# A change to a kernel

A Trainium2 kernel in raw Bass. Each change is traced through the code before it is run; then its result is given, and at the end why.

## The inputs

From the reference program:

~~~python
D_MODEL = 1024
BATCH = 1
SEQ = 512
DEPTH = 1
LRU_WIDTH = 512
LRU_BLOCKS = 8
LRU_BLOCK_DIM = LRU_WIDTH // LRU_BLOCKS
LRU_CONV = 4
LRU_C = 8.0
N_HEADS = 8
HEAD_DIM = 64
ATT_WIDTH = N_HEADS * HEAD_DIM
MIX_WIDTH = LRU_WIDTH + ATT_WIDTH
IN_WIDTH = 2 * LRU_WIDTH + 3 * ATT_WIDTH
MOBA_BLOCK = 256
MOBA_TOPK = 3
Q_CHUNK = 32
D_FF = 3072
FFN_CONV = 3
PLE_DIM = 256
EPS = 1e-6
NEG = -1e30
kernel_name = "hymba_rglru_moba_convffn_ple"
_drawn_inputs = setup_inputs
def setup_inputs(seed: int = 0) -> dict:
    key = jax.random.key(seed)
    ks = jax.random.split(key, 24)
    f32 = jnp.float32
    def nrm(k, shape, scale):
        return jax.random.normal(k, shape, f32) * scale
    def gain(k, shape):
        return 1.0 + 0.05 * jax.random.normal(k, shape, f32)
    u = jax.random.uniform(ks[9], (DEPTH, LRU_WIDTH), f32, 0.9, 0.999)
    a0 = u ** (1.0 / LRU_C)
    lru_lambda = jnp.log(a0) - jnp.log1p(-a0)
    return {
        "x": nrm(ks[0], (BATCH, SEQ, D_MODEL), 1.0),
        "p": nrm(ks[1], (DEPTH, BATCH, SEQ, PLE_DIM), 1.0),
        "ln_mix": gain(ks[2], (DEPTH, D_MODEL)),
        "w_in": nrm(ks[3], (DEPTH, D_MODEL, IN_WIDTH), D_MODEL ** -0.5),
        "conv_w": nrm(ks[4], (DEPTH, LRU_CONV, LRU_WIDTH), LRU_CONV ** -0.5),
        "conv_b": nrm(ks[5], (DEPTH, LRU_WIDTH), 0.01),
        "gate_a_w": nrm(ks[6], (DEPTH, LRU_BLOCKS, LRU_BLOCK_DIM, LRU_BLOCK_DIM), LRU_BLOCK_DIM ** -0.5),
        "gate_a_b": nrm(ks[7], (DEPTH, LRU_WIDTH), 0.01),
        "gate_x_w": nrm(ks[8], (DEPTH, LRU_BLOCKS, LRU_BLOCK_DIM, LRU_BLOCK_DIM), LRU_BLOCK_DIM ** -0.5),
        "gate_x_b": nrm(ks[10], (DEPTH, LRU_WIDTH), 0.01),
        "lru_lambda": lru_lambda,
        "q_gain": gain(ks[11], (DEPTH, HEAD_DIM)),
        "k_gain": gain(ks[12], (DEPTH, HEAD_DIM)),
        "w_out": nrm(ks[13], (DEPTH, MIX_WIDTH, D_MODEL), MIX_WIDTH ** -0.5),
        "ln_ffn": gain(ks[14], (DEPTH, D_MODEL)),
        "w_up": nrm(ks[15], (DEPTH, D_MODEL, 2 * D_FF), D_MODEL ** -0.5),
        "ffn_conv_w": nrm(ks[16], (DEPTH, FFN_CONV, D_FF), FFN_CONV ** -0.5),
        "ffn_conv_b": nrm(ks[17], (DEPTH, D_FF), 0.01),
        "w_down": nrm(ks[18], (DEPTH, D_FF, D_MODEL), D_FF ** -0.5),
        "ln_ple": gain(ks[19], (DEPTH, D_MODEL)),
        "w_ple_gate": nrm(ks[20], (DEPTH, D_MODEL, D_MODEL), D_MODEL ** -0.5),
        "w_ple_proj": nrm(ks[21], (DEPTH, PLE_DIM, D_MODEL), PLE_DIM ** -0.5),
    }
def setup_inputs(seed=0):
    import zlib
    import numpy as np
    out = dict(_drawn_inputs(seed))
    spreads = {}
    factors = {'gate_a_b': 64.0,
     'gate_x_b': 60.922,
     'q_gain': 6.474,
     'k_gain': 7.162,
     'ffn_conv_b': 8.0,
     'ln_ple': 7.356,
     'conv_b': 2.798}
    for name, (base, spread) in spreads.items():
        noise = np.random.default_rng([zlib.crc32(name.encode()), seed]).standard_normal(out[name].shape)
        drawn = base * np.exp(spread * noise) if base else spread * noise
        out[name] = __import__('jax').numpy.asarray(drawn.astype(out[name].dtype))
    for name, factor in factors.items():
        out[name] = (out[name] * factor).astype(out[name].dtype)
    return out
~~~

## The kernel

This version passes the check below. Parts that the changes do not touch are left out, as marked.

~~~python
from contextlib import ExitStack
import concourse.bass as bass
from concourse import mybir
F32 = mybir.dt.float32
F32R = mybir.dt.float32r
I32 = mybir.dt.int32
ALU = mybir.AluOpType
ACT = mybir.ActivationFunctionType
AX = mybir.AxisListType
P = 128
T = 512
TT = T // P
D = 1024
KD = D // P
LRU = 512
LT = LRU // P
HEADS = 8
DH = 64
PAIRS = HEADS // 2
FF = 3072
FT = FF // P
# ... lines 22 to 24 left out
RING = 4
CW = 1024
KB = 1024
C_XL = 0
C_GL = C_XL + LT
C_Q = C_GL + LT
C_K = C_Q + 4
C_V = C_K + 4
# ... lines 33 to 40 stand in the diff
V_LN_MIX, V_CONV_W, V_CONV_B, V_BA, V_BX, V_LAM = 0, 8, 24, 28, 32, 40
V_LN_FFN, V_LN_PLE, V_QG, V_KG, NA = 44, 52, 60, 61, 62
V_FCW, V_FCB, NB = NA, NA + 3 * FT, 4 * FT
NV = NA + NB
# ... lines 45 to 53 left out
    for half, tiles in enumerate(halves):
# ... lines 55 to 60 left out
STEPS = 2 * PAIRS
V_ORDER = (0, 1, 2, 3)
TURNED = [(0, 0, 512, (0,)), (512, 1, 512, (1, 3)), (1024, 2, 256, (2,))]
PV_BANK = 7
TEND = 0
FILL_BANK = [2, 3, 7, 3, 3, 3, 3, 3]
OA_BANK = [3, 4, 5, 6, 0, 1, 2, 7]
# ... lines 68 to 73 stand in the diff
    with ExitStack() as ctx:
        arena = 203 * KB
        base = [nc.sbuf_base + 31 & ~31]
        def at(name, shape, offset, dt=F32):
            return nc.alloc_sbuf_tensor_at(name, shape, dt, offset=base[0] + offset)
        def sem(name):
            return ctx.enter_context(nc.semaphore(name))
        raw = [at(f"raw{s}", [P, CW], 4 * KB * s) for s in range(RING)]
        whi = [at(f"whi{s}", [P, CW], 4 * KB * (4 + s), F32R) for s in range(RING)]
        wlo = [at(f"wlo{s}", [P, CW], 4 * KB * (8 + s), F32R) for s in range(RING)]
        res = at("res", [P, KD, T], 48 * KB)
        uhi = at("uhi", [P, KD, T], 64 * KB, F32R)
        ulo = at("ulo", [P, KD, T], 80 * KB, F32R)
        BIG = 96 * KB
# ... lines 88 to 100 left out
        qT = [at("qThi", [P, PAIRS, T], BIG + 76 * KB, F32R), at("qTlo", [P, PAIRS, T], 207 * KB, F32R)]
        kT = [at(f"kT{p}", [P, 2, T], off * KB, F32R) for p, off in enumerate((180, 184, 96, 100))]
        k_more = [None] + [at(f"k_more{p}", [P, 2, T], off * KB, F32R) for p, off in ((1, 188), (2, 215), (3, 192))]
        q_spare = [None, k_more[1][:, 0, :], k_more[1][:, 1, :], k_more[2][:, 0, :]]
        gw = at("gw", [P, LT, P], BIG + 92 * KB)
        gwlo = at("gwlo", [P, LT, P], BIG + 92 * KB, F32R)
# ... lines 107 to 119 stand in the diff
        acc = at("acc", [P, T], 202 * KB)
        C0 = 204 * KB
        ident = at("ident", [P, P], C0)
        ones = at("ones", [P, P], C0 + 512)
        ones_r = at("ones_r", [P, P], C0 + 2560, F32R)
        vec = at("vec", [P, NV], C0 + 1024)
# ... lines 126 to 130 left out
        diag_hi, diag_lo = at("diag_hi", [P, T], TMP + 6 * KB, F32R), at("diag_lo", [P, T], TMP + 4 * KB, F32R)
        acc_hi, acc_lo = at("acc_hi", [P, T], TMP, F32R), at("acc_lo", [P, T], TMP + 2 * KB, F32R)
        rstd_hi = at("rstd_hi", [P, TT], C0 + 1728, F32R)
        lead = at("lead", [P, KD + 2 * P], TMP + 6 * KB)
# ... lines 135 to 142 stand in the diff
        lam4 = vec[:, V_LAM:V_LAM + LT]
        spe4 = at("spe4", [P, LT], C0 + 2304)
        hb12 = at("hb12", [P, 3 * LT], C0 + 2336)
        assert C0 + 2560 + 512 <= 207 * KB and base[0] + 219 * KB <= nc.sbuf_usable_end
        def parts(st):
# ... lines 148 to 154 stand in the diff
        w_hi, w_lo = sem("w_hi"), sem("w_lo")
        chunk_done = sem("chunk_done")
        x_in = [sem(f"x_in{j}") for j in range(TT)]
        vec_in, gw_in, p_in = sem("vec_in"), sem("gw_in"), sem("p_in")
        half_in = [sem(f"half_in{k}") for k in range(KD + 1)]
        half_hi, half_lo, xl_done = sem("half_hi"), sem("half_lo"), sem("xl_done")
        wg_ok = sem("wg_ok")
        ident_ok, dist_ok, pool_step = sem("ident_ok"), sem("dist_ok"), sem("pool_step")
        sp_step, sp_ok = sem("sp_step"), sem("sp_ok")
        exp_lam, exp_ok_lru, row_sq = sem("exp_lam"), sem("exp_ok_lru"), sem("row_sq")
        u_hi, u_lo = sem("u_hi"), sem("u_lo")
# ... lines 166 to 172 left out
        den_ok, lru_step, y_ok, y_hi, y_lo = (sem(n) for n in ("den_ok", "lru_step", "y_ok", "y_hi", "y_lo"))
# ... lines 174 to 179 left out
        low_ok = sem("low_ok")
        v_rows, s_mid, v_hi, v_lo, qg_ok = sem("v_rows"), sem("s_mid"), sem("v_hi"), sem("v_lo"), sem("qg_ok")
        s_done, logit_ok, exp_ok, rinv_ok, prob_ok, top_ok = (
            sem(n) for n in ("s_done", "logit_ok", "exp_ok", "rinv_ok", "prob_ok", "top_ok"))
        pt_done, prT_hi, prT_lo, pv_done = (sem(n) for n in ("pt_done", "prT_hi", "prT_lo", "pv_done"))
        pv_moved, att_ok, att_hi, att_lo = (sem(n) for n in ("pv_moved", "att_ok", "att_hi", "att_lo"))
        half_done = sem("half_done")
# ... lines 187 to 194 stand in the diff
        block = ctx.enter_context(nc.Block())
        @block.sync
        def _(sp):
# ... lines 198 to 203 stand in the diff
            def load_slab(k):
                sp.dma_start(res[:, k, :], x_t[:, k, :]).then_inc(slab_in[k], 16)
            def load_x(j):
                sp.dma_start(xtok[:, j, :], x[j * P:(j + 1) * P, :]).then_inc(x_in[j], 16)
            def load_half(k):
                half_cols = slice((k % 2) * LRU, (k % 2 + 1) * LRU)
                sp.dma_start(raw[k // 2][:, half_cols], weights[(k // 2) * P:(k // 2 + 1) * P, half_cols]).then_inc(half_in[k], 16)
# ... lines 211 to 257 left out
            def key_twice(p):
                sp.wait_ge(k_out[p - 1], 32)
                sp.dma_start(kT[p][lower, :, :].bitcast(F32), kT[p][upper, :, :].bitcast(F32)).then_inc(k_two[p - 1], 16)
# ... lines 261 to 263 left out
            load(C_OA + 1, (C_OA + 1) % RING)
            key_out(3)
            key_twice(2)
# ... lines 267 to 279 stand in the diff
            sp.wait_ge(fin_ok, KD)
            sp.dma_start(out[:, KD - 1, T // 2:T], fin[:, KD - 1, T // 2:T]).then_inc(out_done, 16)
            sp.wait_ge(out_done, 16 * (KD + 1))
        @block.gpsimd
        def _(pool):
# ... lines 285 to 290 left out
            pool.wait_ge(pool_step, 2)
            nc.gpsimd.tensor_copy(dist[:, :], iota[:, :]).then_inc(pool_step, 1)
            pool.wait_ge(pool_step, 3)
# ... lines 294 to 300 stand in the diff
            for n in range(KD + 1):
                k = max(n - 1, 0)
                w = slice(n * 2 * P if n else P, (n + 1) * 2 * P) if n < 2 else slice((k % 2) * LRU, (k % 2 + 1) * LRU)
                pool.wait_ge(half_hi, n + 1)
                nc.gpsimd.tensor_tensor(wlo[k // 2][:, w], raw[k // 2][:, w] if n else lead[:, KD + P:KD + 2 * P],
                                        whi[k // 2][:, w].bitcast(F32), ALU.subtract).then_inc(half_lo, 1)
# ... lines 307 to 328 left out
            pool.wait_ge(prob_ok, 10)
            both_parts(C_OA + 2, 2)
            att_split(1)
# ... lines 332 to 341 stand in the diff
            nc.gpsimd.tensor_tensor(fin[:, KD - 1, left], sg[:, KD - 1, left], res[:, KD - 1, left], ALU.add).then_inc(left_out, 1)
        @block.scalar
        def _(act):
            act.dma_start(lead[:, :], lead_in[:, :]).then_inc(half_in[0], 16)
            def hi_part(c, s, use_done=True):
                act.wait_ge(raw_in[s], (c - s) * (16 // RING) if not isinstance(c, int) else 16 * (c // RING))
                if use_done:
                    act.wait_ge(chunk_done, c - (RING - 1))
                nc.scalar.activation(whi[s][:, :], raw[s][:, :], ACT.Copy).then_inc(w_hi, 1)
# ... lines 351 to 355 left out
            def norm_x(c):
                act.wait_ge(slab_in[c], 16)
                nc.scalar.activation(uhi[:, c, :], res[:, c, :], ACT.Copy,
                                     scale=lead[:, c:c + 1]).then_inc(u_hi, 1)
# ... lines 360 to 382 left out
            for j in range(TT):
                nc.scalar.activation(diag_hi[:, j * P:(j + 1) * P], ident[:, :], ACT.Copy,
                                     scale=rstd_hi[:, j:j + 1].bitcast(F32)).then_inc(diag_ok, 1)
# ... lines 386 to 389 left out
            def tap(m):
                act.wait_ge(xs_ok, m + 1)
                nc.scalar.activation(bank[m][:, :], lq[:, m, :], ACT.Identity,
                                     bias=vec[:, V_CONV_B + m:V_CONV_B + m + 1],
                                     scale=vec[:, V_CONV_W + 3 * LT + m:V_CONV_W + 3 * LT + m + 1]).then_inc(tap_ok, 1)
# ... lines 395 to 492 left out
            for n, j in enumerate(V_ORDER):
# ... lines 494 to 497 left out
                nc.scalar.activation(vs[:, j, :, 0:DH], bank[j][:, :].rearrange("p (h d) -> p h d", d=DH), ACT.Copy,
                                     scale=rstd1[:, j:j + 1]).then_inc(v_hi, 1)
# ... lines 500 to 531 left out
            def norm_hi(m):
                act.wait_ge(res_add, m + 1)
                nc.scalar.activation(uhi[:, m, :], res[:, m, :], ACT.Copy,
                                     scale=vec[:, m + V_LN_FFN:m + V_LN_FFN + 1]).then_inc(u_hi, 1)
# ... lines 536 to 547 left out
                square(m)
            hi_part(C_UP + RING, 0)
            hi_part(C_UP + RING + 1, 1)
# ... lines 551 to 590 stand in the diff
                else:
                    act.wait_ge(chunk_done, C_PP + 1)
                nc.scalar.activation(pp[:, t, :], mbank[t][:, :], ACT.Copy).then_inc(pp_ok, 1)
# ... lines 594 to 610 left out
        def _(dve):
# ... lines 612 to 861 left out
            def split_sum(n):
                dve.wait_ge(acc_ok, n * KD)
                V.tensor_copy(acc_hi[:, :], acc[:, :]).then_inc(acc_split, 1)
                dve.wait_ge(acc_split, 2 * n - 1)
                V.tensor_tensor(acc_lo[:, :], acc[:, :], acc_hi[:, :].bitcast(F32), ALU.subtract).then_inc(acc_split, 1)
            split_sum(1)
            dve.wait_ge(sos_done, 1)
            V.tensor_scalar(rbc[:, :], mbank[7][:, :], 1.0 / D, EPS, ALU.mult, ALU.add).then_inc(ms_ok, 1)
# ... lines 870 to 918 stand in the diff
            dve.wait_ge(std_ok, 3)
            V.reciprocal(rbc[:, :], rbc[:, :]).then_inc(rbc_ok, 1)
            dve.wait_ge(rbc_ok, 3)
            def scale_gate(m, c):
                V.tensor_tensor(sg[:, m, c], mbank[m][:, c], rbc[:, c], ALU.mult).then_inc(gate_ok, 1)
# ... lines 924 to 944 left out
            V.tensor_tensor(sg[:, KD - 1, halves[0]], sg[:, KD - 1, halves[0]], mbank[3][:, 0:T // 2], ALU.mult).then_inc(mul_ok, 1)
            dve.wait_ge(last_done, 2)
            finish(KD, KD - 1, halves[1], mbank[4][:, 0:T // 2])
# ... lines 948 to 959 stand in the diff
                    w = slice((w0 + k) * P, (w0 + k + 1) * P)
                    last = three(o, whi[s][:, w], wlo[s][:, w], vhi[:, k0 + k, :], vlo[:, k0 + k, :],
                                 start and k == 0, stop and k == n_k - 1)
                if done:
                    last.then_inc(chunk_done, 1)
            def tokens(c, s, o, vhi, vlo, k0, start, stop, rows=None, between=None):
                pe.wait_ge(w_lo, c - (RING - 1))
                for j in range(TT):
                    for k in range(2):
                        t, w = slice(j * P, (j + 1) * P), slice(k * T, (k + 1) * T)
                        last = three(o[j][:, :], vhi[:, k0 + k, t], vlo[:, k0 + k, t], whi[s][:, w], wlo[s][:, w],
# ... lines 971 to 977 left out
            def x_lru(k):
                s = k // 2
                w = [slice((k % 2) * LRU + m * P, (k % 2) * LRU + (m + 1) * P) for m in range(LT)]
                first = 0
                if k == 0:
# ... lines 983 to 985 left out
                    first = 1
# ... lines 987 to 996 left out
                for m in range(first, LT):
                    if k == 0 and m == 2:
                        pe.wait_ge(half_lo, 2)
                    last = mm(bank[m][:, :], wlo[s][:, w[m]], uhi[:, k, :], start=False, stop=False)
                if k % 2:
                    last.then_inc(chunk_done, 1)
            def x_lru_last(m):
                for k in (KD - 2, KD - 1):
# ... lines 1005 to 1008 left out
                    last = three(bank[m][:, :], whi[3][:, w], wlo[3][:, w], uhi[:, k, :], ulo[:, k, :], False, k == KD - 1)
# ... lines 1010 to 1143 left out
            def out_att(s, tiles):
                pe.wait_ge(w_lo, C_OA + s - (RING - 1))
                for k, half in sorted(((k, half) for k in tiles for half in range(2)), key=lambda o: (o[0] // 2, o[1])):
# ... lines 1147 to 1151 left out
                    last = three(bank[OA_BANK[2 * s + half]][:, :], whi[s][:, w], wlo[s][:, w],
# ... lines 1153 to 1192 left out
            def channel_sum(k):
                if k == 4:
                    pe.wait_ge(acc_split, 2)
                    mm(mbank[7][:, :], ones_r[:, :], acc_hi[:, :], start=True, stop=False)
                    mm(mbank[7][:, :], ones_r[:, :], acc_lo[:, :], start=False, stop=True).then_inc(sos_done, 1)
            for s in range(2, 4):
                channels(C_UP + s, s, mbank[s][:, :], uhi, ulo, 0, KD, True, True,
                         before=channel_sum if s == 3 else None)
            for s in range(4):
# ... lines 1202 to 1230 stand in the diff
            def gate_first(k):
                pe.wait_ge(u_lo, 2 * KD + k + 1)
            def channel_sum_3(k):
                if k == 0:
                    pe.wait_ge(acc_split, 4)
                    mm(mbank[7][:, :], ones_r[:, :], acc_hi[:, :], start=True, stop=False)
                    mm(mbank[7][:, :], ones_r[:, :], acc_lo[:, :], start=False, stop=True).then_inc(sos_done, 1)
# ... lines 1238 to 1246 stand in the diff
            pe.wait_ge(ms_ok, 3)
            channels(C_PG + KD - 1, (C_PG + KD - 1) % RING, mbank[KD - 1][:, :], uhi, ulo, 0, KD, True, True)
            for half in range(2):
                pe.wait_ge(gate_ok, TT + half)
                project(C_PQ % RING, TT - 1, mbank[TT - 1 + half][:, 0:T // 2],
                        slice(half * (T // 2), (half + 1) * (T // 2))).then_inc(last_done, 1)
def kernel(**inputs):
# ... lines 1254 to 1258 left out
    def chunk(w, r0, nk, c0, width):
        return w[r0:r0 + nk * P, c0:c0 + width].reshape(nk, P, width).transpose(1, 0, 2).reshape(P, nk * width)
    def columns(v):
        return v.reshape(-1, P).T
    w_in, w_out, w_up, w_down, w_pp, w_pg = (a[n] for n in ("w_in", "w_out", "w_up", "w_down", "w_ple_proj", "w_ple_gate"))
    chunks = [chunk(w_in, 2 * s * P, 2, 0, LRU) for s in range(LT)]
# ... lines 1265 to 1272 stand in the diff
    vectors = [columns(a["ln_mix"]), columns(a["conv_w"]), columns(a["conv_b"]), columns(a["gate_a_b"]), np.concatenate([a["gate_x_b"].reshape(2 * LT, DH).T] * 2),
               columns(a["lru_lambda"]), columns(a["ln_ffn"]), columns(a["ln_ple"]),
               np.concatenate([a["q_gain"]] * 2)[:, None], np.concatenate([a["k_gain"]] * 2)[:, None],
               columns(a["ffn_conv_w"]), columns(a["ffn_conv_b"])]
    gates = np.zeros((P, LT, P), np.float32)
    for b in range(2 * LT):
        e, m = b % 2, b // 2
        pair = (a["gate_a_w"][b], a["gate_x_w"][b])
# ... lines 1281 to 1285 left out
    for name, v in packed.items():
        v = np.ascontiguousarray(v)
        arrays[f"in_{name}"] = v
        args.append(nc.dram_tensor(f"in_{name}", list(v.shape), mybir.dt.from_np(v.dtype), kind="ExternalInput").ap())
# ... lines 1290 to 1293 left out
~~~

## The check

Each version is built for the chip and then run in the instruction-level simulator with its race detector on. The run must end, and the outputs must be finite and agree with the reference within bounds. A version can fail by a data race, a semaphore race, a deadlock, NaN or inf, wrong values, a read of memory that it has not written, or a refusal by the build. The simulator fills memory that was never written with NaN and refuses most reads of bytes that still belong to an earlier tile.

## Change 1, to the kernel above

~~~diff
--- before.py
+++ after.py
@@ -33,8 +33,10 @@
 C_OL = C_V + 4
 C_OA = C_OL + 4
 C_UP = C_OA + 4
-C_DN = C_UP + 2 * FT
-C_PP = C_DN + 3 * KD
+PHASES = 3
+PH_CHUNKS = 2 * FT // PHASES + KD
+PH_PAIRS = FT // PHASES // 2
+C_PP = C_UP + PHASES * PH_CHUNKS
 C_PG = C_PP + 1
 C_PQ = C_PG + KD
 N_CHUNKS = C_PQ + 1
@@ -68,6 +70,20 @@
 S_OFF = {3: 0, 2: 512, 0: 896, 1: 1024}
 PT_OFF = {0: 0, 1: 512, 3: 896, 2: 1024}
 S_COLS = 1280
+DOWN = [(0, 0), (1, 0), (0, 1), (1, 1), (2, 0), (2, 1), (3, 0), (3, 1)]
+HALF = T // 2
+B11, B22, T6, T7, T4, T3, T1 = range(7)
+def up_chunk(f, half):
+    return C_UP + f // 8 * PH_CHUNKS + f % 8 * 2 + half
+def down_chunk(n):
+    return C_UP + n // KD * PH_CHUNKS + 16 + n % KD
+def down_index(c):
+    ph, i = divmod(c - C_UP, PH_CHUNKS)
+    return ph * KD + i - 16 if 0 <= ph < PHASES and i >= 16 else None
+def whole_count(c):
+    if c < C_UP:
+        return c - (RING - 1)
+    return c - (RING - 1) - KD * min((c - C_UP) // PH_CHUNKS, PHASES)
 def slope(h):
     return 2.0 ** (-8.0 * (h + 1) / HEADS)
 def build(nc, x, x_t, p_t, lead_in, weights, vectors, gates, out):
@@ -107,13 +123,18 @@
         gwhi = at("gwhi", [P, LT, P], BIG + 56 * KB, F32R)
         xchi = at("xchi", [P, 2, T], BIG + 84 * KB, F32R)
         xclo = at("xclo", [P, 2, T], BIG + 88 * KB, F32R)
-        acthi = at("acthi", [P, FT, T], BIG, F32R)
-        actlo = at("actlo", [P, FT, T], BIG + 48 * KB, F32R)
+        ahi = at("ahi", [P, PH_PAIRS, 7, HALF], BIG, F32R)
+        alo = at("alo", [P, PH_PAIRS, 7, HALF], BIG + 28 * KB, F32R)
+        xhi = [at(f"xhi{s}", [P, 3 * HALF], BIG + (56 + 3 * s) * KB, F32R) for s in range(RING)]
+        xlo = [at(f"xlo{s}", [P, 3 * HALF], BIG + (68 + 3 * s) * KB, F32R) for s in range(RING)]
+        ws = [at(f"ws{b}", [P, 5, HALF], off * KB) for b, off in enumerate((176, 181, 186, 212))]
         pp = at("pp", [P, KD - TT, T], BIG + 16 * KB)
         sg = at("sg", [P, KD, T], BIG + 32 * KB)
         fin = at("fin", [P, KD, T], BIG + 48 * KB)
         TMP = 192 * KB
         tmp = at("tmp", [P, 4, T], TMP)
+        yq = tmp[:, 2:4, :].rearrange("p t (h w) -> p (t h) w", w=HALF)
+        ts = at("ts", [P, 5, HALF], 207 * KB)
         iota = at("iota", [P, T], TMP, I32)
         rbc = at("rbc", [P, T], 200 * KB)
         dist = at("dist", [P, T], 202 * KB)
@@ -135,8 +156,8 @@
         wg = at("wg", [P, P], 211 * KB)
         junk = [at("junk0", [P, D], TMP + 2 * KB), at("junk1", [P, D], 207 * KB)]
         ptok = at("ptok", [P, 2, T], 207 * KB)
-        pThi = at("pThi", [P, 2, T], 211 * KB, F32R)
-        pTlo = at("pTlo", [P, 2, T], 215 * KB, F32R)
+        pThi = at("pThi", [P, 2, T], 176 * KB, F32R)
+        pTlo = at("pTlo", [P, 2, T], 181 * KB, F32R)
         ss1, rstd1 = (small[:, 4 * i:4 * i + 4] for i in range(2))
         rstd_lo = small[:, 12:16]
         z4, az4, e4, w4, s4, q4, h4 = (small[:, 16 + 4 * i:20 + 4 * i] for i in range(7))
@@ -148,7 +169,10 @@
             return score_tiles(st)
         def parts_upto(st):
             return sum(len(parts(i)) for i in range(st))
-        bank = [ctx.enter_context(nc.psum_tensor(f"bank{i}", [P, 512], F32)) for i in range(8)]
+        psum = ctx.enter_context(nc.psum_tensor("psum", [P, 8 * 512], F32))
+        bank = [psum[:, 512 * i:512 * (i + 1)] for i in range(8)]
+        cell = psum[:, :].rearrange("p (b w) -> p b w", w=HALF)
+        SETS = ((0, 1, 3, 4), (5, 6, 7, 2))
         mbank = [bank[i] for i in (3, 4, 0, 1, 2, 5, 6, 7)]
         slab_in = [sem(f"slab_in{k}") for k in range(KD)]
         raw_in = [sem(f"raw_in{s}") for s in range(RING)]
@@ -187,8 +211,10 @@
         part_ok = sem("part_ok")
         res_add = sem("res_add")
         sqr, acc_ok, sos_done = sem("sqr"), sem("acc_ok"), sem("sos_done")
-        g_out, f_tap, f_conv, f_gelu, v_out, f_prod, act_hi, act_lo = (
-            sem(n) for n in ("g_out", "f_tap", "f_conv", "f_gelu", "v_out", "f_prod", "act_hi", "act_lo"))
+        g_out, f_tap, f_conv, f_gelu, v_out, f_prod, t_ok, act_hi, act_lo = (
+            sem(n) for n in ("g_out", "f_tap", "f_conv", "f_gelu", "v_out", "f_prod", "t_ok", "act_hi", "act_lo"))
+        w_sum, s1_ok, d_hi, d_lo, d_step = (sem(n) for n in ("w_sum", "s1_ok", "d_hi", "d_lo", "d_step"))
+        x_low = [sem(f"x_low{s}") for s in range(RING)]
         p_hi, p_lo, pp_done, pp_ok = (sem(n) for n in ("p_hi", "p_lo", "pp_done", "pp_ok"))
         last_done, left_out = sem("last_done"), sem("left_out")
         gate_ok, sig_ok, mul_ok, fin_ok, out_done = (sem(n) for n in ("gate_ok", "sig_ok", "mul_ok", "fin_ok", "out_done"))
@@ -198,6 +224,11 @@
             def load(c, s):
                 if isinstance(c, int) and c < 2 * RING:
                     sp.wait_ge(half_lo, 2 * (c - RING) + 3)
+                elif isinstance(c, int) and down_index(c - RING) is not None:
+                    sp.wait_ge(d_lo, 2 * (down_index(c - RING) + 1))
+                    sp.wait_ge(w_sum, 2 * (down_index(c - RING) + 1))
+                elif isinstance(c, int):
+                    sp.wait_ge(w_lo, whole_count(c - RING))
                 else:
                     sp.wait_ge(w_lo, c - (2 * RING - 1))
                 sp.dma_start(raw[s][:, :], weights[bass.ds(c * P, P), :]).then_inc(raw_in[s], 16)
@@ -267,13 +298,11 @@
             load(C_OA + 2, (C_OA + 2) % RING)
             key_twice(3)
             load(C_OA + 3, (C_OA + 3) % RING)
-            sp.wait_ge(s_done, 2 * STEPS)
-            sp.dma_start(ptok[:, :, :], p_t[:, :, :]).then_inc(p_in, 16)
-            with sp.Fori(C_UP // RING, N_CHUNKS // RING) as i:
-                for s in range(RING):
-                    load(i * RING + s, s)
-            for c in range(N_CHUNKS // RING * RING, N_CHUNKS):
+            for c in range(C_UP, N_CHUNKS):
                 load(c, c % RING)
+                if c == C_PP + 1:
+                    sp.wait_ge(act_lo, 2 * PHASES * PH_PAIRS)
+                    sp.dma_start(ptok[:, :, :], p_t[:, :, :]).then_inc(p_in, 16)
             for m in range(KD - 1):
                 sp.wait_ge(fin_ok, m + 1)
                 sp.dma_start(out[:, m, :], fin[:, m, :]).then_inc(out_done, 16)
@@ -294,7 +323,7 @@
             nc.gpsimd.affine_select(out=dist[:, :], in_=dist[:, :], compare_op=ALU.is_ge, fill=NEG, base=T - P,
                                     pattern=[[-1, T]], channel_multiplier=1).then_inc(dist_ok, 1)
             def lo_part(c, s):
-                pool.wait_ge(w_hi, c - (RING - 1))
+                pool.wait_ge(w_hi, whole_count(c) if isinstance(c, int) else c - (RING - 1))
                 nc.gpsimd.tensor_tensor(wlo[s][:, 0:CW // 2], raw[s][:, 0:CW // 2], whi[s][:, 0:CW // 2].bitcast(F32), ALU.subtract)
                 nc.gpsimd.tensor_tensor(wlo[s][:, CW // 2:CW], raw[s][:, CW // 2:CW], whi[s][:, CW // 2:CW].bitcast(F32),
                                         ALU.subtract).then_inc(w_lo, 1)
@@ -332,10 +361,34 @@
             pool.wait_ge(prob_ok, 14)
             both_parts(C_OA + 3, 3)
             att_split(2)
-            with pool.Fori(C_UP // RING, N_CHUNKS // RING) as i:
-                for s in range(RING):
-                    lo_part(s + i * RING, s)
-            for c in range(N_CHUNKS // RING * RING, N_CHUNKS):
+            def first_sum(n):
+                c = down_chunk(n)
+                s, quarter = c % RING, raw[c % RING][:, :].rearrange("p (b w) -> p b w", w=HALF)
+                pool.wait_ge(raw_in[s], 16 * (c // RING))
+                if n >= RING:
+                    pool.wait_ge(x_low[n % RING], 16 * (n // RING))
+                nc.gpsimd.tensor_tensor(ws[n % RING][:, 4, :], quarter[:, 2, :], quarter[:, 3, :], ALU.add).then_inc(s1_ok, 1)
+            def down_low(n):
+                s = down_chunk(n) % RING
+                pool.wait_ge(d_hi, 4 * n + 1)
+                nc.gpsimd.tensor_tensor(wlo[s][:, 0:CW // 2], raw[s][:, CW // 2:CW], whi[s][:, 0:CW // 2].bitcast(F32),
+                                        ALU.subtract).then_inc(d_lo, 1)
+                pool.wait_ge(d_hi, 4 * n + 2)
+                nc.gpsimd.tensor_tensor(wlo[s][:, CW // 2:CW], ws[n % RING][:, 0:2, :].rearrange("p b w -> p (b w)"),
+                                        whi[s][:, CW // 2:CW].bitcast(F32), ALU.subtract).then_inc(d_lo, 1)
+                pool.wait_ge(d_hi, 4 * n + 4)
+                pool.dma_start(xlo[s][:, :], ws[n % RING][:, 2:5, :].rearrange("p b w -> p (b w)"), accum_op=ALU.add).then_inc(x_low[s], 16)
+            for ph in range(PHASES):
+                for i in range(16):
+                    if i == 14:
+                        first_sum(KD * ph)
+                    c = C_UP + ph * PH_CHUNKS + i
+                    lo_part(c, c % RING)
+                for i in range(KD):
+                    if i < KD - 1:
+                        first_sum(KD * ph + i + 1)
+                    down_low(KD * ph + i)
+            for c in range(C_PP, N_CHUNKS):
                 lo_part(c, c % RING)
             left = slice(0, T // 2)
             pool.wait_ge(mul_ok, KD)
@@ -551,40 +604,80 @@
             hi_part(C_UP + RING + 2, 2)
             act.wait_ge(ms_ok, 2)
             nc.scalar.activation(rbc[:, :], rbc[:, :], ACT.Sqrt).then_inc(std_ok, 1)
-            def mlp(it, early=False):
-                for t in range(2):
-                    f = it * 2 + t
-                    c = it * 4 + (C_UP + 2 * t)
-                    if not early:
-                        hi_part(c + RING, 2 * t)
-                    act.wait_ge(g_out, f + 1)
-                    nc.scalar.activation(tmp[:, 2 + t, :], tmp[:, t, :], ACT.Identity, bias=0.0,
-                                         scale=vec[:, bass.ds(f + (V_FCW + 2 * FT), 1)]).then_inc(f_tap, 1)
-                    if not early:
-                        hi_part(c + RING + 1, 2 * t + 1)
-                    act.wait_ge(f_conv, f * 2 + 2)
-                    nc.scalar.activation(tmp[:, 2 + t, :], tmp[:, 2 + t, :], ACT.Gelu_apprx_tanh,
-                                         bias=vec[:, bass.ds(f + V_FCB, 1)]).then_inc(f_gelu, 1)
-                    if early and t == 0:
-                        hi_part(c + RING + 3, 3)
-                    act.wait_ge(f_prod, f + 1)
-                    act.wait_ge(chunk_done, C_UP)
-                    nc.scalar.activation(acthi[:, f, :], tmp[:, 2 + t, :], ACT.Copy).then_inc(act_hi, 1)
-            mlp(0, early=True)
-            with act.Fori(1, FT // 2) as it:
-                mlp(it)
-            for k in range(2):
-                act.wait_ge(p_in, 16)
-                nc.scalar.activation(pThi[:, k, :], ptok[:, k, :], ACT.Copy).then_inc(p_hi, 1)
-            with act.Fori(0, 2) as i:
-                for m in range(4):
-                    for s in range(3):
-                        hi_part(i * 12 + (C_DN + RING + 3 * m + s), (3 * m + s) % RING)
-                    act.wait_ge(acc_ok, i * 4 + (KD + m - 1))
-                    act.wait_ge(res_add, i * 4 + (KD + m + 1))
-                    nc.scalar.activation(uhi[:, i * 4 + m, :], res[:, i * 4 + m, :], ACT.Copy,
-                                         scale=vec[:, bass.ds(i * 4 + (V_LN_PLE + m), 1)]).then_inc(u_hi, 1)
-                    nc.scalar.activation(tmp[:, 2 + m % 2, :], res[:, i * 4 + m, :], ACT.Square).then_inc(sqr, 1)
+            def tap_up(f):
+                act.wait_ge(g_out, f + 1)
+                nc.scalar.activation(tmp[:, 2 + f % 2, :], tmp[:, f % 2, :], ACT.Identity, bias=0.0,
+                                     scale=vec[:, f + V_FCW + 2 * FT:f + V_FCW + 2 * FT + 1]).then_inc(f_tap, 1)
+            def gelu_up(f):
+                act.wait_ge(f_conv, f * 2 + 2)
+                nc.scalar.activation(tmp[:, 2 + f % 2, :], tmp[:, 2 + f % 2, :], ACT.Gelu_apprx_tanh,
+                                     bias=vec[:, f + V_FCB:f + V_FCB + 1]).then_inc(f_gelu, 1)
+            def act_pair(pair):
+                act.wait_ge(f_prod, 2 * pair + 2)
+                act.wait_ge(chunk_done, C_UP + pair // PH_PAIRS * PH_CHUNKS)
+                nc.scalar.activation(ahi[:, pair % PH_PAIRS, 0:2, :], yq[:, 0:4:3, :], ACT.Copy).then_inc(act_hi, 1)
+                act.wait_ge(t_ok, 3 * (pair + 1))
+                nc.scalar.activation(ahi[:, pair % PH_PAIRS, 2:7, :], ts[:, :, :], ACT.Copy).then_inc(act_hi, 1)
+            def down_high(n):
+                c = down_chunk(n)
+                s, sums = c % RING, ws[n % RING][:, :, :].rearrange("p b w -> p (b w)")
+                act.wait_ge(raw_in[s], 16 * (c // RING))
+                act.wait_ge(chunk_done, c - (RING - 1))
+                nc.scalar.activation(whi[s][:, 0:CW // 2], raw[s][:, CW // 2:CW], ACT.Copy).then_inc(d_hi, 1)
+                act.wait_ge(w_sum, 2 * n + 1)
+                nc.scalar.activation(whi[s][:, CW // 2:CW], sums[:, 0:2 * HALF], ACT.Copy).then_inc(d_hi, 1)
+                act.wait_ge(w_sum, 2 * n + 2)
+                act.wait_ge(s1_ok, n + 1)
+                nc.scalar.activation(xhi[s][:, :], sums[:, 2 * HALF:5 * HALF], ACT.Copy).then_inc(d_hi, 1)
+                act.wait_ge(d_hi, 4 * n + 3)
+                nc.scalar.activation(xlo[s][:, :], xhi[s][:, :].bitcast(F32), ACT.Copy, scale=-1.0).then_inc(d_hi, 1)
+            def high(c):
+                if down_index(c) is None:
+                    hi_part(c, c % RING)
+                else:
+                    down_high(down_index(c))
+            def norm_ple(j):
+                act.wait_ge(d_step, 6 * (4 * (PHASES - 1) + j + 1))
+                for m in (2 * j, 2 * j + 1):
+                    nc.scalar.activation(uhi[:, m, :], res[:, m, :], ACT.Copy,
+                                         scale=vec[:, V_LN_PLE + m:V_LN_PLE + m + 1]).then_inc(u_hi, 1)
+                    act.wait_ge(acc_ok, KD + m - 1)
+                    nc.scalar.activation(tmp[:, 2 + m % 2, :], res[:, m, :], ACT.Square).then_inc(sqr, 1)
+            for ph in range(PHASES):
+                for p in range(PH_PAIRS):
+                    pair = ph * PH_PAIRS + p
+                    f, c = 2 * pair, up_chunk(2 * pair, 0)
+                    if pair:
+                        high(c + RING)
+                    tap_up(f)
+                    if pair:
+                        high(c + RING + 1)
+                    gelu_up(f)
+                    high(c + RING + (2 if pair else 3))
+                    tap_up(f + 1)
+                    if pair and p < PH_PAIRS - 1:
+                        high(c + RING + 3)
+                    gelu_up(f + 1)
+                    if p == PH_PAIRS - 1:
+                        high(c + RING + 3)
+                    act_pair(pair)
+                for i in range(KD):
+                    high(down_chunk(ph * KD + i) + RING)
+                    if ph == PHASES - 1:
+                        if i == 3:
+                            norm_ple(0)
+                        elif i == 4:
+                            norm_ple(1)
+                        elif i == 5:
+                            act.wait_ge(p_in, 16)
+                            act.wait_ge(x_low[0], 16 * 2 * PHASES)
+                            act.wait_ge(d_lo, 2 * (PHASES * KD - 3))
+                            for k in range(2):
+                                nc.scalar.activation(pThi[:, k, :], ptok[:, k, :], ACT.Copy).then_inc(p_hi, 1)
+                        elif i == 6:
+                            norm_ple(2)
+                        elif i == 7:
+                            norm_ple(3)
             def keep_pp(t):
                 if t < TT - 1:
                     act.wait_ge(pp_done, t + 1)
@@ -870,49 +963,132 @@
             dve.wait_ge(std_ok, 2)
             V.reciprocal(rbc[:, :], rbc[:, :]).then_inc(rbc_ok, 1)
             dve.wait_ge(rbc_ok, 2)
-            def mlp(it, first, b0=0):
-                for t in range(2):
-                    f = it * 2 + t
-                    c = it * 4 + (C_UP + 2 * t)
-                    g, y = tmp[:, t, :], tmp[:, 2 + t, :]
-                    dve.wait_ge(chunk_done, c + 1)
-                    if not first:
-                        dve.wait_ge(f_prod, f - 1)
-                    V.tensor_tensor(g, mbank[b0 + 2 * t][:, :], rbc[:, :], ALU.mult).then_inc(g_out, 1)
-                    dve.wait_ge(f_tap, f + 1)
-                    for k in range(1, 3):
-                        V.scalar_tensor_tensor(y[:, k:T], g[:, 0:T - k], vec[:, bass.ds(f + (V_FCW + (2 - k) * FT), 1)],
-                                               y[:, k:T], ALU.mult, ALU.add).then_inc(f_conv, 1)
-                        dve.wait_ge(f_conv, f * 2 + k)
-                    dve.wait_ge(chunk_done, c + 2)
-                    V.tensor_tensor(g, mbank[b0 + 2 * t + 1][:, :], rbc[:, :], ALU.mult).then_inc(v_out, 1)
-                    dve.wait_ge(v_out, f + 1)
-                    dve.wait_ge(f_gelu, f + 1)
-                    V.tensor_tensor(y, g, y, ALU.mult).then_inc(f_prod, 1)
-                    dve.wait_ge(act_hi, f + 1)
-                    V.tensor_tensor(actlo[:, f, :], y, acthi[:, f, :].bitcast(F32), ALU.subtract).then_inc(act_lo, 1)
-            mlp(0, True)
-            mlp(1, False, 4)
-            with dve.Fori(2, FT // 2) as it:
-                mlp(it, False)
-            def down(i, m):
-                dve.wait_ge(chunk_done, i * 12 + (C_DN + 3 * m + 3))
-                V.tensor_tensor(res[:, i * 4 + m, :], res[:, i * 4 + m, :], mbank[4 + m][:, :], ALU.add).then_inc(res_add, 1)
-                dve.wait_ge(u_hi, i * 4 + (2 * KD + m + 1))
-                V.scalar_tensor_tensor(ulo[:, i * 4 + m, :], res[:, i * 4 + m, :], vec[:, bass.ds(i * 4 + (V_LN_PLE + m), 1)],
-                                       uhi[:, i * 4 + m, :].bitcast(F32), ALU.mult, ALU.subtract).then_inc(u_lo, 1)
-                dve.wait_ge(sqr, i * 4 + (KD + m + 1))
-                dve.wait_ge(acc_ok, i * 4 + (KD + m))
-                V.tensor_tensor(acc[:, :], acc[:, :], tmp[:, 2 + m % 2, :], ALU.add).then_inc(acc_ok, 1)
+            def up_gate(f):
+                g = tmp[:, f % 2, :]
+                dve.wait_ge(chunk_done, up_chunk(f, 0) + 1)
+                if f >= 2:
+                    dve.wait_ge(f_prod, f - 1)
+                V.tensor_tensor(g, mbank[4 * (f // 2 % 2) + 2 * (f % 2)][:, :], rbc[:, :], ALU.mult).then_inc(g_out, 1)
+            def up_conv(f):
+                g, y = tmp[:, f % 2, :], tmp[:, 2 + f % 2, :]
+                dve.wait_ge(f_tap, f + 1)
+                for k in range(1, 3):
+                    w = f + V_FCW + (2 - k) * FT
+                    V.scalar_tensor_tensor(y[:, k:T], g[:, 0:T - k], vec[:, w:w + 1], y[:, k:T], ALU.mult, ALU.add).then_inc(f_conv, 1)
+                    dve.wait_ge(f_conv, f * 2 + k)
+            def up_value(f):
+                dve.wait_ge(chunk_done, up_chunk(f, 1) + 1)
+                V.tensor_tensor(tmp[:, f % 2, :], mbank[4 * (f // 2 % 2) + 2 * (f % 2) + 1][:, :], rbc[:, :], ALU.mult).then_inc(v_out, 1)
+            def up_product(f):
+                g, y = tmp[:, f % 2, :], tmp[:, 2 + f % 2, :]
+                dve.wait_ge(v_out, f + 1)
+                dve.wait_ge(f_gelu, f + 1)
+                V.tensor_tensor(y, g, y, ALU.mult).then_inc(f_prod, 1)
+            def pair_sums(pair):
+                dve.wait_ge(f_prod, 2 * pair + 2)
+                if pair:
+                    dve.wait_ge(act_lo, 2 * pair)
+                V.tensor_tensor(ts[:, 0:2, :], yq[:, 0:4:2, :], yq[:, 1:4:2, :], ALU.add).then_inc(t_ok, 1)
+                V.tensor_tensor(ts[:, 2:4, :], yq[:, 0:2, :], yq[:, 2:4, :], ALU.subtract).then_inc(t_ok, 1)
+                V.tensor_tensor(ts[:, 4, :], yq[:, 0, :], yq[:, 3, :], ALU.add).then_inc(t_ok, 1)
+            def low_plain(pair):
+                dve.wait_ge(act_hi, 2 * pair + 1)
+                V.tensor_tensor(alo[:, pair % PH_PAIRS, 0:2, :], yq[:, 0:4:3, :], ahi[:, pair % PH_PAIRS, 0:2, :].bitcast(F32),
+                                ALU.subtract).then_inc(act_lo, 1)
+            def low_sums(pair):
+                dve.wait_ge(act_hi, 2 * pair + 2)
+                dve.wait_ge(t_ok, 3 * (pair + 1))
+                V.tensor_tensor(alo[:, pair % PH_PAIRS, 2:7, :], ts[:, :, :], ahi[:, pair % PH_PAIRS, 2:7, :].bitcast(F32),
+                                ALU.subtract).then_inc(act_lo, 1)
+            def weight_sums_1(n):
+                c = down_chunk(n)
+                s, quarter = c % RING, raw[c % RING][:, :].rearrange("p (b w) -> p b w", w=HALF)
+                dve.wait_ge(raw_in[s], 16 * (c // RING))
+                if n >= RING:
+                    dve.wait_ge(d_lo, 2 * (n - RING + 1))
+                    dve.wait_ge(x_low[n % RING], 16 * (n // RING))
+                V.tensor_tensor(ws[n % RING][:, 0:2, :], quarter[:, 0:2, :], quarter[:, 2:4, :], ALU.subtract).then_inc(w_sum, 1)
+            def weight_sums_2(n):
+                quarter = raw[down_chunk(n) % RING][:, :].rearrange("p (b w) -> p b w", w=HALF)
+                V.tensor_tensor(ws[n % RING][:, 2:4, :], quarter[:, 0:2, :], quarter[:, 3:1:-1, :], ALU.add).then_inc(w_sum, 1)
+            def combine(n):
+                j = n % 4
+                r = res[:, 2 * j:2 * j + 2, :].rearrange("p m (h w) -> p (m h) w", w=HALF)
+                b0, b1, b2, b3 = SETS[j % 2]
+                dve.wait_ge(chunk_done, down_chunk(n // 4 * KD + DOWN.index((j, 1))) + 1)
+                def add(k, at_, src, op):
+                    if k >= 2:
+                        dve.wait_ge(d_step, 6 * n + k)
+                    return V.tensor_tensor(r[:, at_, :], r[:, at_, :], src, op).then_inc(d_step, 1)
+                def both(b, half):
+                    return cell[:, 2 * b + half, :].unsqueeze(1).to_broadcast([P, 2, HALF])
+                corners = slice(0, 4, 3)
+                add(0, slice(1, 3), cell[:, 2 * b0 + 1:2 * b1 + 1:2 * (b1 - b0) - 1, :], ALU.add)
+                add(1, corners, both(b3, 0), ALU.add)
+                add(2, slice(0, 3, 2), both(b1, 1), ALU.subtract)
+                add(3, slice(1, 4, 2), cell[:, 2 * b0:2 * b0 + 2, :], ALU.add)
+                add(4, corners, cell[:, 2 * b2:2 * b2 + 2, :], ALU.add)
+                add(5, corners, cell[:, 2 * b0:2 * b1 + 1:2 * (b1 - b0), :], ALU.subtract)
+            def finish_ple(j):
+                for m in (2 * j, 2 * j + 1):
+                    dve.wait_ge(u_hi, 2 * KD + m + 1)
+                    V.scalar_tensor_tensor(ulo[:, m, :], res[:, m, :], vec[:, V_LN_PLE + m:V_LN_PLE + m + 1],
+                                           uhi[:, m, :].bitcast(F32), ALU.mult, ALU.subtract).then_inc(u_lo, 1)
+                    dve.wait_ge(sqr, KD + m + 1)
+                    dve.wait_ge(acc_ok, KD + m)
+                    V.tensor_tensor(acc[:, :], acc[:, :], tmp[:, 2 + m % 2, :], ALU.add).then_inc(acc_ok, 1)
+            dve.wait_ge(acc_ok, KD)
+            for ph in range(PHASES):
+                n0 = ph * KD
+                for p in range(PH_PAIRS):
+                    pair = ph * PH_PAIRS + p
+                    f = 2 * pair
+                    last = p == PH_PAIRS - 1
+                    up_gate(f)
+                    if p:
+                        low_sums(pair - 1)
+                    up_conv(f)
+                    up_value(f)
+                    up_product(f)
+                    if p >= 2:
+                        weight_sums_1(n0 + 2 * p - 4)
+                        weight_sums_2(n0 + 2 * p - 4)
+                    up_gate(f + 1)
+                    up_conv(f + 1)
+                    if p >= 2:
+                        weight_sums_1(n0 + 2 * p - 3)
+                        weight_sums_2(n0 + 2 * p - 3)
+                    up_value(f + 1)
+                    up_product(f + 1)
+                    pair_sums(pair)
+                    low_plain(pair)
+                weight_sums_1(n0 + 4)
+                low_sums(pair)
+                weight_sums_2(n0 + 4)
+                if ph == PHASES - 1:
+                    V.memset(acc[:, :], 0.0).then_inc(lru_step, 1)
+                    dve.wait_ge(lru_step, n_step[0] + 1)
+                weight_sums_1(n0 + 5)
+                weight_sums_2(n0 + 5)
+                combine(4 * ph)
+                weight_sums_1(n0 + 6)
+                weight_sums_2(n0 + 6)
+                combine(4 * ph + 1)
+                weight_sums_1(n0 + 7)
+                weight_sums_2(n0 + 7)
+                if ph < PHASES - 1:
+                    combine(4 * ph + 2)
+                    combine(4 * ph + 3)
+            finish_ple(0)
+            combine(4 * ph + 2)
+            finish_ple(1)
+            dve.wait_ge(x_low[1], 16 * 2 * PHASES)
             for k in range(2):
                 dve.wait_ge(p_hi, k + 1)
                 V.tensor_tensor(pTlo[:, k, :], ptok[:, k, :], pThi[:, k, :].bitcast(F32), ALU.subtract).then_inc(p_lo, 1)
-            dve.wait_ge(acc_ok, KD)
-            V.memset(acc[:, :], 0.0).then_inc(lru_step, 1)
-            dve.wait_ge(lru_step, n_step[0] + 1)
-            with dve.Fori(0, 2) as i:
-                for m in range(4):
-                    down(i, m)
+            combine(4 * ph + 3)
+            finish_ple(2)
+            finish_ple(3)
             split_sum(2)
             dve.wait_ge(sos_done, 2)
             V.tensor_scalar(rbc[:, :], mbank[7][:, :], 1.0 / D, EPS, ALU.mult, ALU.add).then_inc(ms_ok, 1)
@@ -948,12 +1124,12 @@
         @block.tensor
         def _(pe):
             mm = nc.tensor.matmul
-            def three(o, ahi, alo, bhi, blo, start, stop):
-                mm(o, ahi, bhi, start=start, stop=False)
-                mm(o, ahi, blo, start=False, stop=False)
-                return mm(o, alo, bhi, start=False, stop=stop)
+            def three(o, ahi, alo, bhi, blo, start, stop, shared=False):
+                mm(o, ahi, bhi, start=start, stop=False, skip_group_check=shared)
+                mm(o, ahi, blo, start=False, stop=False, skip_group_check=shared)
+                return mm(o, alo, bhi, start=False, stop=stop, skip_group_check=shared)
             def channels(c, s, o, vhi, vlo, k0, n_k, start, stop, w0=0, done=True, before=None):
-                pe.wait_ge(w_lo, c - (RING - 1))
+                pe.wait_ge(w_lo, whole_count(c))
                 for k in range(n_k):
                     if before:
                         before(k)
@@ -1202,29 +1378,59 @@
                 if s == 3:
                     pe.wait_ge(ms_ok, 2)
                 channels(C_UP + 4 + s, s, mbank[4 + s][:, :], uhi, ulo, 0, KD, True, True)
-            with pe.Fori(2, FT // 2) as it:
+            def up_pair(pair):
+                ph, p = divmod(pair, PH_PAIRS)
                 for t in range(2):
                     for half in range(2):
-                        s = 2 * t + half
-                        pe.wait_ge((g_out, v_out)[half], it * 2 + (t - 1))
-                        channels(it * 4 + (C_UP + s), s, mbank[s][:, :], uhi, ulo, 0, KD, True, True)
-            pe.wait_ge(g_out, FT - 1)
-            pe.wait_ge(v_out, FT - 1)
-            with pe.Fori(0, 2) as i:
-                for m in range(4):
-                    pe.wait_ge(res_add, i * 4 + (KD + m - 3))
-                    for s in range(3):
-                        pe.wait_ge(act_lo, 8 * (s + 1))
-                        channels(i * 12 + (C_DN + 3 * m + s), (3 * m + s) % RING, mbank[4 + m][:, :], acthi, actlo,
-                                 8 * s, 8, s == 0, s == 2)
+                        f = 2 * pair + t
+                        c = up_chunk(f, half)
+                        if p >= 2:
+                            pe.wait_ge((g_out, v_out)[half], f - 3)
+                        elif t == 0 and half == 0:
+                            pe.wait_ge(d_step, 6 * (4 * (ph - 1) + 3 + p))
+                        channels(c, c % RING, mbank[4 * (p % 2) + 2 * t + half][:, :], uhi, ulo, 0, KD, True, True)
+            def down(n):
+                ph, i = divmod(n, KD)
+                j, h = DOWN[i]
+                s = down_chunk(n) % RING
+                if h == 0 and j < 2:
+                    pe.wait_ge(g_out, 8 * ph + 6 + 2 * j)
+                    pe.wait_ge(v_out, 8 * ph + 6 + 2 * j)
+                elif h == 0:
+                    pe.wait_ge(d_step, 6 * (4 * ph + j - 1))
+                b0, b1, b2, b3 = SETS[j % 2]
+                products = ((2 * b2, whi, wlo, 3, T7), (2 * b2 + 1, whi, wlo, 2, T6), (2 * b0 + 1, whi, wlo, 0, T3),
+                            (2 * b1 + 1, whi, wlo, 1, T4), (2 * b0, xhi, xlo, 5, B22), (2 * b1, xhi, xlo, 4, B11),
+                            (2 * b3, xhi, xlo, 6, T1))
+                pe.wait_ge(d_lo, 2 * (n + 1))
+                pe.wait_ge(act_lo, 2 * (PH_PAIRS * ph + 2 * h + 2))
+                begun = set()
+                for at_, high, low, q, x in products:
+                    if q == 5:
+                        pe.wait_ge(x_low[s], 16 * (n // RING + 1))
+                    for k in range(2):
+                        w = slice((q % 4) * HALF + k * P, (q % 4) * HALF + (k + 1) * P)
+                        first = h == 0 and at_ // 2 not in begun
+                        begun.add(at_ // 2)
+                        last = three(cell[:, at_, :], high[s][:, w], low[s][:, w], ahi[:, 2 * h + k, x, :], alo[:, 2 * h + k, x, :],
+                                     first, h == 1 and k == 1, True)
+                last.then_inc(chunk_done, 1)
+            for pair in range(2, PH_PAIRS):
+                up_pair(pair)
+            for ph in range(PHASES):
+                for n in range(KD * ph, KD * (ph + 1)):
+                    down(n)
+                if ph < PHASES - 1:
+                    for pair in range(PH_PAIRS * (ph + 1), PH_PAIRS * (ph + 2)):
+                        up_pair(pair)
             def project(s, t, o, c):
                 for k in range(2):
                     w = slice(k * T + t * P, k * T + (t + 1) * P)
                     last = three(o, whi[s][:, w], wlo[s][:, w], pThi[:, k, c], pTlo[:, k, c], k == 0, k == 1)
                 return last
             pe.wait_ge(p_lo, 2)
-            pe.wait_ge(v_out, FT)
-            pe.wait_ge(w_lo, C_PP - (RING - 1))
+            pe.wait_ge(d_step, 6 * (4 * PHASES - 1))
+            pe.wait_ge(w_lo, whole_count(C_PP))
             for t in range(TT):
                 last = project(C_PP % RING, t, mbank[t][:, :], slice(0, T))
                 last.then_inc(pp_done if t < TT - 1 else chunk_done, 1)
@@ -1238,9 +1444,11 @@
             for m in range(KD - 1):
                 if m < TT:
                     pe.wait_ge(pp_ok, m + 1)
+                else:
+                    pe.wait_ge(d_step, 24 * PHASES)
                 channels(C_PG + m, (C_PG + m) % RING, mbank[m][:, :], uhi, ulo, 0, KD, True, True,
                          before={0: gate_first, 1: channel_sum_3}.get(m))
-            pe.wait_ge(w_lo, C_PQ - (RING - 1))
+            pe.wait_ge(w_lo, whole_count(C_PQ))
             for t in range(TT - 1):
                 pe.wait_ge(gate_ok, t + 1)
                 project(C_PQ % RING, t, mbank[t][:, :], slice(0, T)).then_inc(pp_done, 1)
@@ -1265,8 +1473,12 @@
     chunks += [chunk(w_in, 0, KD, LRU + m * P, P) for m in range(LT)]
     chunks += [chunk(w_in, 2 * s * P, 2, 2 * LRU + t * T, T) for t in range(3) for s in range(4)]
     chunks += [chunk(w_out, part * LRU, LT, s * 2 * P, 2 * P) for part in range(2) for s in range(4)]
-    chunks += [chunk(w_up, 0, KD, half * FF + f * P, P) for f in range(FT) for half in range(2)]
-    chunks += [chunk(w_down, s * D, KD, m * P, P) for m in range(KD) for s in range(3)]
+    for ph in range(PHASES):
+        chunks += [chunk(w_up, 0, KD, half * FF + f * P, P) for f in range(8 * ph, 8 * (ph + 1)) for half in range(2)]
+        for j, h in DOWN:
+            quarters = w_down.reshape(PHASES, 2, 2, 2, P, D // HALF, 2, P)[ph, h, :, :, :, j]
+            chunks.append(np.concatenate([quarters[:, e, :, m].transpose(1, 0, 2).reshape(P, 2 * P)
+                                          for e, m in ((0, 1), (1, 0), (0, 0), (1, 1))], axis=1))
     chunks += [chunk(w_pp, 0, 2, 0, T)]
     chunks += [chunk(w_pg, 0, KD, m * P, P) for m in range(KD)]
     chunks += [chunk(w_pp, 0, 2, T, T)]
~~~

### Trace

1. Hunks in order.
- Constants: `C_UP`=28, `PH_CHUNKS`=24, `PH_PAIRS`=4, `C_PP`=100, `N_CHUNKS`=110.
- Index helpers `down_chunk`, `whole_count`.
- SBUF (KB): `ahi` 96–124, `alo` 124–152, `xhi` 152–164, `xlo` 164–176, `ws` at 176/181/186/212 (5 each), `ts` 207–212; `pThi`, `pTlo` move to 176, 181.
- One PSUM tensor, `cell` = half banks, `SETS`.
- Ten new semaphores.
- SP: unrolled loads, `ptok` load moved, `s_done` wait removed.
- Pool: `first_sum`, `down_low`, an accumulating DMA.
- ACT, DVE, PE: phased MLP, seven-product down projection.
- Host: quarter packing.

2. Counts. `down_chunk(n)`=44+24·ph+i, so slot = n%4, and `x_low[s]` equals `x_low[n % RING]`. Whole chunks 4..43 give `w_hi`=40; `whole_count(52)`=49−8=41 and `whole_count(100)`=97−24=73 agree. ACT's `high` calls cover 35 (pair 0), 36–47, 48–55 in the down loop, and finally 103, which is `C_PP`+3 as in the removed loop. Each chunk appears once. Calls of `channels` for earlier chunks are left out.

3. Arithmetic. Rows split as f=8ph+4h+2k+e, so pair 2h+k matches `ahi[:, 2 * h + k]`. Quarters are A21, A12, A11, A22. `whi` holds A11, A22, A21−A11, A12−A22. `quarter[:, 3:1:-1]` is (3,2), so `xhi` holds A21+A22, A12+A11, A11+A22. `ts` holds B11+B12, B21+B22, B11−B21, B12−B22, B11+B22, matching indices T6, T7, T4, T3, T1 = 2..6. Cells: 2b2=M7, 2b2+1=M6, 2b0+1=M3, 2b1+1=−M4, 2b0=M5, 2b1=M2, 2b3=M1. The slice in `add(0)` gives cells 1,2 (set 0) and 11,12 (set 1): M3, M2. Summing the six adds: C11=M1+M4+M7−M5, C12=M3+M5, C21=M2+M4, C22=M1+M3+M6−M2. These are Strassen's identities.

4. Two groups in one bank: does a second `start` wipe a partial sum? `first = h == 0 and at_ // 2 not in begun` sets it once per bank. The Trainium skill, "PSUM — Partial Sum Buffer", gives this as a working idiom when columns are disjoint: the later group finds its bits clear and overwrites. The interleaved (1,0) chunk uses banks 5,6,7,2, apart from 0,1,3,4.

5. Bank reuse. `mbank[0:4]` = banks 3,4,0,1 = set 0; `mbank[4:8]` = set 1. `down(0)` waits `g_out`, `v_out` ≥ 6 (f=4,5 read), `down(1)` ≥ 8. j=2 waits `d_step` 6, j=3 waits 12. Phase 1: p=0 waits 18 (combine 2), p=1 waits 24; p≥2 waits f−3, the count of f−4. `project` waits 66, `mbank[4..6]` wait 72, and `channel_sum_3` on bank 7 follows `acc_split` 4, after `combine(11)`. Every PE write follows the last DVE read of its bank.

6. `combine` on DVE. `add(0)` writes r[1:3], `add(1)` writes r[0], r[3]: disjoint. From k=2 each waits `6 * n + k`. The corners written by `add(5)` of n are covered by the next combine's wait 6(n+1)+2 before the same j returns. Each add has a single PSUM input.

7. `raw` reuse. `load(48)` waits `d_lo` 2 and `w_sum` 2. `d_lo` follows `d_hi` 1, ACT's read. Pool's `first_sum(0)` carries no wait here; the Trainium skill, "TensorE: Matmul & The Clock Gate", calls GpSimd strict FIFO per Q7 core and ACT/DVE strict FIFO, and the later `down_low` covers the same partitions, so its completion closes this read.

8. `ws`, `xlo` and the accumulating DMA. ACT writes `xlo` = −`xhi` after `d_hi` 4n+3; Pool issues the DMA after `d_hi` 4n+4, which also follows `w_sum` 2n+2 and `s1_ok` n+1. So `xlo` is written under its own name before the accumulate reads it. PE waits `x_low[s]` 16(n//4+1) before the first `xhi` product (q==5). Rewrites of `ws` for n=4 wait `d_lo` 2 and `x_low[0]` 16 on DVE, `x_low[0]` 16 on Pool. The next DMA on a slot follows `chunk_done`, so one is in flight per semaphore. The Trainium skill, "DMA: Bandwidth & Descriptors", puts both accumulate and the cast into float32r on GpSimd's queue, which is the queue used; on the two combined it does not say.

9. `tmp`, `ts`, `ahi`. `act_lo` reaches 2(pair+1) after `low_sums(pair)`. `pair_sums` waits 2·pair, behind `act_hi` 2·pair, so both readers of `ts` are done. `tap_up(f)` overwrites y after `g_out` f+1, raised by a DVE instruction behind `low_plain` in that FIFO. `act_pair(4)` waits `chunk_done` 52, the last down chunk of phase 0. PE waits `act_lo` 4 for h=0 and 8 for h=1: pairs 0–1 and 2–3.

10. Aliases at the end. `ptok` (207–211) overlaps `ts`: SP waits `act_lo` 24, which also implies the removed `s_done` wait. `pThi` overlaps `ws[0]`, last used at n=20: waits `x_low[0]` 96 and `d_lo` 42. `pTlo` overlaps `ws[1]`, n=21: `x_low[1]` 96 covers the DMA, and Pool's read is covered by `combine(10)` waiting for chunk 97, for which PE waited `d_lo` 44.

11. A cycle at the first phase change? `high(44)` needs `w_sum` 2, issued after `up_product(4)`, and `first_sum(0)`, whose load 44 needs only chunk 40's low part. `high(46)` follows `gelu_up(6)` and needs `w_sum` 6, issued after `up_product(6)`. `high(47)` needs `w_sum` 8, after `up_conv(7)`, fed by the earlier `tap_up(7)`. `weight_sums_1(4)` needs `down_low(0)` only, then `low_sums(3)` frees `down(2)` and `combine(0)`. Every wait points backwards.

12. A cycle at the tail? `norm_ple(0)` needs `d_step` 54, `norm_ple(1)` 60 and `acc_ok` 9, 10 from `finish_ple(0)`. `p_in` follows `load(101)`, which needs `d_lo` 44 from `down_low(21)`, behind `down_high(21)` at i=1. ACT writes `pThi` at i=5, before `norm_ple(3)` needs `combine(11)`, which DVE issues after `pTlo`. `u_hi`, `u_lo`, `sqr`, `acc_ok` end at their old totals. `res_add` loses eight increments with their waits; any later user is left out.

13. Forecast. Indices, banks, aliases and semaphore counts close on printed lines, and the arithmetic is exact apart from somewhat larger rounding. The riskiest new access is the accumulating DMA into `xlo`, closed by `pool.wait_ge(d_hi, 4 * n + 4)` before it and `pe.wait_ge(x_low[s], 16 * (n // RING + 1))` after it. A refusal of that DMA's float32r destination is possible but does not follow from any printed line. The version is expected to pass.

Verdict before the run: it passes the check (chance of passing: 70 in 100).

### Result

The version passed the check. It also gave the right result on a Trainium2 chip.

## Why change 1 passed

A near version read memory that it had not written, or went out of bounds:

~~~text
RuntimeError: Attempt to read data for sbuf tensor yq_115 (id: 72) accessed memory that's potentially conflicting with
  - tmp_114 (line 94, 
~~~

From that version to this one:

~~~diff
--- before.py
+++ after.py
@@ -134,5 +134,5 @@
         TMP = 192 * KB
         tmp = at("tmp", [P, 4, T], TMP)
-        yq = at("yq", [P, 4, HALF], TMP + 4 * KB)
+        yq = tmp[:, 2:4, :].rearrange("p t (h w) -> p (t h) w", w=HALF)
         ts = at("ts", [P, 5, HALF], 207 * KB)
         iota = at("iota", [P, T], TMP, I32)
@@ -173,5 +173,5 @@
         bank = [psum[:, 512 * i:512 * (i + 1)] for i in range(8)]
         cell = psum[:, :].rearrange("p (b w) -> p b w", w=HALF)
-        SETS = ((0, 1, 3, 4), (2, 5, 6, 7))
+        SETS = ((0, 1, 3, 4), (5, 6, 7, 2))
         mbank = [bank[i] for i in (3, 4, 0, 1, 2, 5, 6, 7)]
         slab_in = [sem(f"slab_in{k}") for k in range(KD)]
@@ -1125,8 +1125,8 @@
         def _(pe):
             mm = nc.tensor.matmul
-            def three(o, ahi, alo, bhi, blo, start, stop):
-                mm(o, ahi, bhi, start=start, stop=False)
-                mm(o, ahi, blo, start=False, stop=False)
-                return mm(o, alo, bhi, start=False, stop=stop)
+            def three(o, ahi, alo, bhi, blo, start, stop, shared=False):
+                mm(o, ahi, bhi, start=start, stop=False, skip_group_check=shared)
+                mm(o, ahi, blo, start=False, stop=False, skip_group_check=shared)
+                return mm(o, alo, bhi, start=False, stop=stop, skip_group_check=shared)
             def channels(c, s, o, vhi, vlo, k0, n_k, start, stop, w0=0, done=True, before=None):
                 pe.wait_ge(w_lo, whole_count(c))
@@ -1414,5 +1414,5 @@
                         begun.add(at_ // 2)
                         last = three(cell[:, at_, :], high[s][:, w], low[s][:, w], ahi[:, 2 * h + k, x, :], alo[:, 2 * h + k, x, :],
-                                     first, h == 1 and k == 1)
+                                     first, h == 1 and k == 1, True)
                 last.then_inc(chunk_done, 1)
             for pair in range(2, PH_PAIRS):
~~~

The projection is Strassen's seven-product scheme, exact apart from rounding. The most fragile new name is `yq`. The activations are written as `y = tmp[:, 2 + f % 2, :]` by `tap_up`, `up_conv`, `gelu_up` and `up_product`. They are read as `yq` by `pair_sums`, `act_pair` and `low_plain`.

The line that holds is `yq = tmp[:, 2:4, :].rearrange("p t (h w) -> p (t h) w", w=HALF)`. It is a view of `tmp`, so writer and reader use one tensor.

The near version had `at("yq", [P, 4, HALF], TMP + 4 * KB)`. A row of `tmp` is 512 × 4 bytes = 2 KB, so rows 2 and 3 span TMP+4 KB to TMP+8 KB. That is exactly the 4 × 256 × 4 = 4 KB of `yq`. No instruction writes under the name `yq`, so the first read, in `pair_sums(0)` or `act_pair(0)`, both released by `f_prod` 2, met bytes owned by `tmp`. The message names that pair: `yq_115` against `tmp_114`.

The rule comes from the message and the check: most reads are refused when their bytes were last written under another tensor. The addresses are the same, so this refusal is likely the simulator's only. No chip run of the near version is shown.

The ordering comes from `f_prod` ≥ 2·pair+2 before each read.

The trace in hindsight. The forecast was right. Step 4 closed the question of a second `start` in one PSUM bank, and steps 8, 9 and 10 closed the DMA and alias risks they name; the recount of 41, 73, cells 1,2 and 11,12, and `d_step` 54, 60, 66, 72 agrees.

The trace never checked `yq`. Step 1 omits the name, and step 9 orders `tmp` without asking under which name `pair_sums` reads it. That was the near version's fault, so it was passed over rather than closed.

Steps 2 and 12 rested on left-out lines: the earlier `channels` calls and later users of `res_add`. The build and the correct chip run settle the doubt of steps 8 and 13 about an accumulating DMA into float32r `xlo`.

To carry over. When a change reads existing SBUF bytes under a new shape, check whether the new name is a view of the written tensor or a second allocation at the same offset. The simulator refuses most reads of SBUF bytes under a name that no instruction wrote.
